# A change to a kernel

A Trainium2 kernel in raw Bass. Each change is traced through the code before it is run; then its result is given, and at the end why.

## The inputs

From the reference program:

~~~python
D_MODEL = 1024
BATCH = 1
SEQ = 256
DEPTH = 4
CHUNK = 64
N_MIXERS = 3
ALPHA = (2.0 * DEPTH) ** 0.25
BETA = (8.0 * DEPTH) ** -0.25
LN_EPS = 1e-5
RMS_EPS = 1e-5
N_SSD_LAYERS = (DEPTH + 2) // 3
N_SWA_LAYERS = (DEPTH + 1) // 3
N_CA_LAYERS = DEPTH // 3
SSD_D_INNER = 2 * D_MODEL
SSD_HEAD_DIM = 64
SSD_N_HEADS = SSD_D_INNER // SSD_HEAD_DIM
SSD_N_GROUPS = 4
SSD_HEADS_PER_GROUP = SSD_N_HEADS // SSD_N_GROUPS
SSD_D_STATE = 128
SSD_CONV = 4
SSD_CONV_DIM = SSD_D_INNER + 2 * SSD_N_GROUPS * SSD_D_STATE
SSD_IN_DIM = SSD_D_INNER + SSD_CONV_DIM + SSD_N_HEADS
SWA_N_HEADS = 16
SWA_N_KV_HEADS = 4
SWA_HEAD_DIM = D_MODEL // SWA_N_HEADS
SWA_GROUP = SWA_N_HEADS // SWA_N_KV_HEADS
SWA_WINDOW = 128
SWA_BAND_CHUNKS = SWA_WINDOW // CHUNK
SWA_IN_DIM = (SWA_N_HEADS + 2 * SWA_N_KV_HEADS) * SWA_HEAD_DIM
CA_N_HEADS = 16
CA_HEAD_DIM = D_MODEL // CA_N_HEADS
CA_PREV_CHUNKS = 8
CA_BAND = (CA_PREV_CHUNKS + 1) * CHUNK
CA_REL_CLIP = 128
MOE_N_EXPERTS = 16
~~~

The reference program's inputs, by name, type and shape:

~~~text
x: float32 [1, 256, 1024]
ssd_w_in: float32 [2, 1024, 5152]
ssd_conv_w: float32 [2, 4, 3072]
ssd_conv_b: float32 [2, 3072]
ssd_dt_bias: float32 [2, 32]
ssd_a_log: float32 [2, 32]
ssd_d_skip: float32 [2, 32]
ssd_norm_w: float32 [2, 2048]
ssd_w_out: float32 [2, 2048, 1024]
swa_w_in: float32 [1, 1024, 1536]
swa_sinks: float32 [1, 16]
swa_w_out: float32 [1, 1024, 1024]
ca_w_in: float32 [1, 1024, 3072]
ca_rel_bias: float32 [1, 16, 192]
ca_w_out: float32 [1, 1024, 1024]
router_w: float32 [1024, 16]
router_bias: float32 [16]
moe_w_gate: float32 [4, 16, 1024, 256]
moe_w_up: float32 [4, 16, 1024, 256]
moe_w_down: float32 [4, 16, 256, 1024]
ln_mix_g: float32 [4, 1024]
ln_mix_b: float32 [4, 1024]
ln_ffn_g: float32 [4, 1024]
ln_ffn_b: float32 [4, 1024]
~~~

## The kernel

This version passes the check below. Parts that the changes do not touch are left out, as marked.

~~~python
from contextlib import ExitStack
import concourse.bass as bass
from concourse import mybir
F32 = mybir.dt.float32
BF16 = mybir.dt.bfloat16
F32R = mybir.dt.float32r
I32 = mybir.dt.int32
ALU = mybir.AluOpType
ACT = mybir.ActivationFunctionType
AX = mybir.AxisListType
P = 128
D = 1024
# ... lines 13 to 34 left out
NE = 16
# ... lines 36 to 42 left out
SLOT_BANKS = (2, 3, 1)
# ... lines 44 to 64 left out
def trunk(nc, a, out):
    ctx = ExitStack()
    with ctx:
# ... lines 68 to 111 left out
        slot_tok = mb("slot_tok", [P, NE, T], BF16)
# ... lines 113 to 170 left out
        ps = [ctx.enter_context(nc.psum_tensor(f"ps{i}", [P, 512], F32)) for i in range(8)]
# ... lines 172 to 174 left out
        S = {n: sem(n) for n in (
            "consts", "par_in", "w_dt_in", "par_rows_d", "par_ps", "par_sb", "a_exp", "a_ps", "a_sb", "rt_in", "x_in",
            "xt_ps", "xt_sb", "v_ready", "xt_hi", "xt_lo", "proj_free", "lngb_in", "tile_used", "tile_hi", "tile_lo", "lhs_hi", "lhs_lo", "pos_ps", "nwin_sb", "disp_sb", "xhi_sb", "xlo_sb", "pro_ps", "fill_ps", "fill_sb", "tok_a", "tok_v", "gates_ps", "gates_hl", "gs_sb", "win_done", "posm_sb", "zeroed",
# ... lines 178 to 231 left out
        def down_half(t, half):
            return t.rearrange("p (f n) -> p f n", f=FT)[:, :, half * 512:half * 512 + 512]
# ... lines 234 to 328 left out
        def _(pe):
# ... lines 330 to 356 left out
            def project_out(L, n_ct, ready):
                for ct in range(n_ct):
# ... lines 359 to 361 left out
                    for tt in range(TT):
                        tok = slice(tt * P, tt * P + P)
                        for half in range(2):
                            c = slice(half * 512, half * 512 + 512)
                            for n, (part, w) in enumerate(((0, tile_hi), (0, tile_lo), (1, tile_hi))):
                                t = pe.matmul(ps[4 + 2 * tt + half][:, :], lhs_parts[:, ct % LB, part, tok], w[:, ct % 2, c],
# ... lines 368 to 531 left out
            def moe(L, g):
# ... lines 533 to 587 left out
                def down(gw, o, e):
# ... lines 589 to 591 left out
                    for half in range(2):
                        pe.wait_ge(S["down_hi"], 2 * E + half + 1)
                        pe.wait_ge(S["down_lo"], 2 * E + half + 1)
                        for f in range(FT):
                            for m, w in enumerate((w_hi[2], w_lo[2])):
                                c = f * D + half * 512
                                t = pe.matmul(ps[1 + half][:, :], hi_lo_h[:, f, :, :].rearrange("p m c -> p (m c)"), w[:, c:c + 512],
                                              start=f == 0 and m == 0, stop=f == FT - 1 and m == 1)
                        t.then_inc(S["yp_ps"], 1)
                def combine(gw, o, e):
                    E = gw * NE + o + (E0 + e)
                    pe.wait_ge(S["sel_tok"], E + 1)
                    for half in range(2):
                        pe.wait_ge(S["ylo_sb"], 2 * E + half + 1)
                        for tt in range(TT):
                            for y in (y_hi, y_lo):
                                t = pe.matmul(ps[4 + 2 * tt + half][:, :], sel[:, e % 2, tt * P:tt * P + P],
                                              y[:, e % 2, half * 512:half * 512 + 512], start=False, stop=False,
                                              skip_group_check=True)
                    t.then_inc(S["comb_ps"], 1)
                def slots(gw):
# ... lines 613 to 619 left out
                    for q in range(NE // 2):
                        if q >= 3:
                            pe.wait_ge(S["tok_v" if (q - 3) % 2 else "tok_a"], gw * 4 + ((q - 3) // 2 + 1))
                        elif q == 2:
                            pe.wait_ge(S["gs_sb"], gw + 1)
                        for r in range(2):
                            for tt in range(TT):
                                t = pe.matmul(ps[SLOT_BANKS[q % 3]][:, r * T + tt * P:r * T + tt * P + P], disp[:, tt, 2 * q + r, :],
                                              ident_r[:, :], start=True, stop=True)
                        t.then_inc(S["pro_ps"], 1)
                    pe.wait_ge(S["tok_a"], gw * 4 + 4)
                    pe.wait_ge(S["tok_v"], gw * 4 + 4)
# ... lines 632 to 677 left out
        def _(act):
# ... lines 679 to 688 left out
            def xt_evac(n):
                for kp in range(4):
                    act.wait_ge(S["xt_ps"], 4 * n + kp + 1)
                    x_t = ps[kp][:, :].rearrange("p (a t) -> p a t", a=2)
                    act.activation(xT[:, 2 * kp:2 * kp + 2, :], x_t, ACT.Copy).then_inc(S["xt_sb"], 1)
                    if n % 2 == 0:
                        act.activation(xt_parts[:, 0, 2 * kp:2 * kp + 2, :], x_t, ACT.Copy).then_inc(S["xt_hi"], 1)
            def tile_high(L, i):
# ... lines 697 to 700 left out
                act.activation(hi, w, ACT.Copy).then_inc(S["tile_hi"], 1)
            def lhs_high(L, lhs, ct, ready, at):
# ... lines 703 to 705 left out
                act.activation(lhs_parts[:, ct % LB, 0, :], lhs[:, ct, :], ACT.Copy).then_inc(S["lhs_hi"], 1)
# ... lines 707 to 710 left out
            def ssd(L):
# ... lines 712 to 731 left out
                for n in range(12):
# ... lines 733 to 740 left out
                    act.activation(xbc[:, s:s + 2, 3:259], ps[(pg0 + n) % 4][:, :].rearrange("p (a t) -> p a t", a=2),
                                   ACT.Copy).then_inc(S["proj_free"], 1)
# ... lines 743 to 779 left out
            def attention(L):
# ... lines 781 to 788 left out
                for n in range(4):
                    tile_high(L, 2 * n + 2)
                    tile_high(L, 2 * n + 3)
                    act.wait_ge(*projected(L, n))
                    act.activation(qT[:, 2 * n:2 * n + 2, :], ps[(pg0 + n) % 4][:, :].rearrange("p (a t) -> p a t", a=2),
                                   ACT.Copy, scale=scale).then_inc(S["proj_free"], 1)
                if kind == SWA:
                    tile_high(L, 10)
                    tile_high(L, 11)
                    act.wait_ge(*projected(L, 4))
                    bank = ps[(pg0 + 4) % 4]
                    for g in range(KVH):
                        src = bank[DH * (g % 2):DH * (g % 2) + DH, (g // 2) * T:(g // 2) * T + T]
                        for half in range(2):
                            ins = act.activation(kT[DH * half:DH * half + DH, g, :], src, ACT.Copy)
                            if g == KVH - 1 and half == 1:
                                ins.then_inc(S["proj_free"], 1)
                    nv = 5
                else:
                    for n in range(4, 8):
                        tile_high(L, 2 * n + 2)
                        tile_high(L, 2 * n + 3)
                        act.wait_ge(*projected(L, n))
                        act.activation(kT[:, 2 * n - 8:2 * n - 6, :],
                                       ps[(pg0 + n) % 4][:, :].rearrange("p (a t) -> p a t", a=2),
                                       ACT.Copy).then_inc(S["proj_free"], 1)
                    nv = 8
                for n in range(nv, N_IN[kind]):
                    act.wait_ge(*projected(L, n))
                    c = 256 * (n - nv)
                    act.activation(v[:, :, c:c + 256], ps[(pg0 + n) % 4][:, :].rearrange("p (a t) -> p a t", a=2),
                                   ACT.Copy).then_inc(S["proj_free"], 1)
                for h in range(AH):
                    act.wait_ge(S["max_sb"], AH * m + h + 1)
                    b = h % 2
                    act.activation(lg[:, b, 0:P], lg[:, b, 0:P], ACT.Exp, bias=hst[:, b, 0:1],
                                   accum_out=hst[:, b, 2:3])
                    if kind == SWA:
                        act.activation(hst[:, b, 4:6], hst[:, b, 0:2], ACT.Exp, bias=sinks[:, h:h + 1])
                    act.activation(lg[:, b, P:SC], lg[:, b, P:SC], ACT.Exp, bias=hst[:, b, 1:2],
                                   accum_out=hst[:, b, 3:4]).then_inc(S["exp_sb"], 1)
                    act.wait_ge(S["pt_ps"], AH * m + h + 1)
                    if h >= 2:
                        act.wait_ge(S["o_ps"], AH * m + h - 1)
                    act.activation(pT[:, b, :], ps[2 + b][:, 0:SC], ACT.Copy).then_inc(S["pt_sb"], 1)
                    if h % 4 == 3:
                        act.wait_ge(S["o_ps"], AH * m + h + 1)
                        c = h // 4
                        act.activation(oT[:, 2 * c:2 * c + 2, :], ps[4 + c][:, :].rearrange("p (a t) -> p a t", a=2),
                                       ACT.Copy).then_inc(S["o_sb"], 1)
                for ct in range(3):
                    lhs_high(L, oT, ct, "o_sb", 4 * m + ct // 2 + 1)
                for ct in range(8):
                    if ct + 2 < 8:
                        tile_high(L, 2 * N_SPLIT[KINDS[L]] + ct + 2)
                    if ct + 3 < 8:
                        lhs_high(L, oT, ct + 3, "o_sb", 4 * m + (ct + 3) // 2 + 1)
            def gate_high(gw, o, e):
                act.wait_ge(loaded_moe[e * UPE % RING], landed_moe(gw, o, e, 0))
                for s in range(2):
                    c = slice(s * UW // 2, (s + 1) * UW // 2)
                    act.wait_ge(S["gate_used"], (gw * NE + o) * 2 + (2 * (E0 + e) + s - 1))
                    act.activation(w_hi[0][:, c], ring[:, e * UPE % RING, c], ACT.Copy).then_inc(S["gate_hi"], 1)
            def down_high(gw, o, e, half):
                act.wait_ge(loaded_moe[(e * UPE + 2) % RING], landed_moe(gw, o, e, 2))
                act.wait_ge(S["yp_ps"], (gw * NE + o) * 2 + (2 * (E0 + e) + half - 1))
                act.activation(down_half(w_hi[2][:, :], half), down_half(ring[:, (e * UPE + 2) % RING, :], half), ACT.Copy)\
                    .then_inc(S["down_hi"], 1)
            def moe(L, g):
                act.activation(x_hi[:, :, :], x[:, :, :], ACT.Copy).then_inc(S["xhi_sb"], 1)
                act.wait_ge(S["rt_ps"], L + 1)
                act.activation(rt[:, 1, :, :], ps[4][:, 0:TT * NE].rearrange("p (a e) -> p a e", a=TT), ACT.Exp,
                               scale=-1.0).then_inc(S["rt_exp"], 1)
                act.wait_ge(S["nwin_sb"], L + 1)
                g1 = act.snap(g + act.value_load(nwin[0:1, 0:1], min_val=1, max_val=T // CAP))
                def fill_evac(gw, o, n, buf, kp, bank):
                    act.wait_ge(S["fill_ps"], gw * FILLS + o * 2 + (n + 1))
                    act.activation(xg[:, buf, 2 * kp:2 * kp + 2, :, :].rearrange("p k e c -> p (k e c)"),
                                   ps[bank][:, :], ACT.Copy).then_inc(S["fill_sb"], 1)
                def step(gw, o, e):
                    E = gw * NE + o + (E0 + e)
                    if e + 1 < NE:
                        gate_high(gw, o, e + 1)
# ... lines 872 to 883 stand in the diff
                            act.wait_ge(S["tok_a"], gw * 4 + 4)
                            act.wait_ge(S["tok_v"], gw * 4 + 4)
                        act.activation(sel[:, (e - 1) % 2, :].unsqueeze(1), slot_tok[:, bass.ds(o + (e - 1), 1), :], ACT.Copy)\
                            .then_inc(S["sel_tok"], 1)
                    for half in range(2):
                        if 1 <= e <= NE:
                            c = slice(half * 512, half * 512 + 512)
                            act.wait_ge(S["yp_ps"], 2 * E + (half - 1))
                            act.activation(y_hi[:, (e - 1) % 2, c], ps[1 + half][:, :], ACT.Copy).then_inc(S["yhi_sb"], 1)
# ... lines 893 to 898 stand in the diff
                        if e < NE - PAIR:
                            fill_evac(gw, o, 4 + 2 * e + r, (e // PAIR + 1) % 2, 2 * (e % PAIR) + r, 3)
                        if r == 0 and e < NE:
                            act.wait_ge(S["ht_ps"], E + 1)
                            act.activation(hi_lo_h[:, :, 0, :], ps[0][:, 0:FT * CAP].rearrange("p (f c) -> p f c", f=FT),
                                           ACT.Copy).then_inc(S["hth_sb"], 1)
                with act.Fori(g, g1) as gw:
                    with act.If(gw > g):
                        gate_high(gw, 0, 0)
                    for kp in range(4):
                        fill_evac(gw, 0, kp, 0, kp, kp)
                    for e in range(PEEL):
                        step(gw, 0, e)
                    with act.Fori(0, (NE - 2 * PEEL) // BODY) as i:
                        o = i * BODY
                        for e in range(PEEL, PEEL + BODY):
                            step(gw, o, e)
                    for e in range(NE - PEEL, NE + 1):
                        step(gw, 0, e)
                return g1
            for name, n in (("gate_hi", 2), ("down_hi", 2), ("fold_sb", 1), ("sil_sb", 1), ("hth_sb", 1), ("yhi_sb", 2),
                            ("sel_tok", 1)):
                act.nop().then_inc(S[name], E0 * n)
            xt_evac(0)
            act.wait_ge(S["par_in"], 16 * 8)
            act.activation(a_row[0:1, :, :], a_row[0:1, :, :], ACT.Exp).then_inc(S["a_exp"], 1)
            g = 0
            for L in range(DEPTH):
                if KINDS[L] == SSD:
                    ssd(L)
                else:
                    attention(L)
                norm(2 * L)
                gate_high(g, 0, 0)
                xt_evac(2 * L + 1)
                g = moe(L, g)
                norm(2 * L + 1)
                if L < DEPTH - 1:
                    xt_evac(2 * L + 2)
        @block.vector
        def _(dve):
            steps = [0]
            def link(ins):
                steps[0] += 1
                ins.then_inc(S["dve_step"], 1)
                dve.wait_ge(S["dve_step"], steps[0])
            dve.wait_ge(S["consts"], 7)
            for to, of in ((ident_r, ident[:, :]), (ones_r, ones[:, :]), (triu_r, triu[:, 0:P])):
                dve.tensor_copy(to[:, :], of).then_inc(S["zeroed"], 1)
            for n in range(2):
                dve.tensor_copy(pick[n * NH:n * NH + NH, :], ident[0:NH, 0:NH]).then_inc(S["zeroed"], 1)
            dve.memset(zero[:, :].bitcast(F32), 0.0).then_inc(S["zeroed"], 1)
            dve.wait_ge(S["par_in"], 16 * 8)
            dve.wait_ge(S["pool_step"], 1)
            for j in range(2):
                dve.tensor_copy(par_rows[0:CT_X, j, 1, :].rearrange("c (r q) -> c r q", r=2),
                                d_rows[:, j, :].unsqueeze(2).to_broadcast([CT_X, 2, DH])).then_inc(S["par_rows_d"], 1)
            def xt_low(L):
                for kp in range(4):
                    k = slice(2 * kp, 2 * kp + 2)
                    dve.wait_ge(S["xt_hi"], 4 * L + kp + 1)
                    dve.tensor_tensor(xt_parts[:, 1, k, :], xT[:, k, :], xt_parts[:, 0, k, :].bitcast(F32), ALU.subtract)\
                        .then_inc(S["xt_lo"], 1)
            def tile_low(L, i):
                _, w, hi, lo = tile_of(L, i)
                dve.wait_ge(S["tile_hi"], tile0(L) + i + 1)
                dve.tensor_tensor(lo, w, hi.bitcast(F32), ALU.subtract).then_inc(S["tile_lo"], 1)
            def lhs_low(L, lhs, ct):
                dve.wait_ge(S["lhs_hi"], lhs0(L) + ct + 1)
                dve.tensor_tensor(lhs_parts[:, ct % LB, 1, :], lhs[:, ct, :], lhs_parts[:, ct % LB, 0, :].bitcast(F32),
                                  ALU.subtract).then_inc(S["lhs_lo"], 1)
            def norm(n):
                if n == 0:
                    dve.wait_ge(S["x_in"], 16)
                def residual(tt):
                    for half in range(2):
                        c = slice(half * 512, half * 512 + 512)
                        dve.scalar_tensor_tensor(x[:, tt, c], x[:, tt, c], ALPHA, ps[4 + 2 * tt + half][:, :],
                                                 ALU.mult, ALU.add).then_inc(S["res_done"], 1)
                def statistics(tt):
                    for half in range(2):
                        c = slice(half * 512, half * 512 + 512)
                        dve.wait_ge(S["res_done"], 4 * n + 2 * tt + half + 1)
                        ins = dve.bn_stats(st[:, tt, half, :], x[:, tt, c])
# ... lines 983 to 1179 left out
                                      ALU.subtract).then_inc(S[("gate_lo", "up_lo")[n]], 1)
            def up_high(gw, o, e):
                dve.wait_ge(loaded_moe[(e * UPE + 1) % RING], landed_moe(gw, o, e, 1))
                for s in range(2):
                    c = slice(s * UW // 2, (s + 1) * UW // 2)
                    dve.wait_ge(S["up_used"], (gw * NE + o) * 2 + (2 * (E0 + e) + s - 1))
                    dve.tensor_copy(w_hi[1][:, c], ring[:, (e * UPE + 1) % RING, c]).then_inc(S["up_hi"], 1)
            def moe(L, g):
                R = lambda n: rt[:, n, :, :]
                small = lambda n, w: rt[:, n, :, :].rearrange("p a e -> p (a e)")[:, 0:TT * w].rearrange("p (a e) -> p a e", e=w)
                low(g, 0, 0, 0)
                up_high(g, 0, 0)
                low(g, 0, 0, 1)
                dve.wait_ge(S["xhi_sb"], L + 1)
                dve.tensor_tensor(x_lo[:, :, :], x[:, :, :], x_hi[:, :, :].bitcast(F32), ALU.subtract).then_inc(S["xlo_sb"], 1)
                dve.wait_ge(S["rt_exp"], L + 1)
                link(dve.tensor_scalar(R(1), R(1), 1.0, None, ALU.add))
                link(dve.reciprocal(R(2), R(1)))
                if L == 0:
                    dve.wait_ge(S["rt_in"], 16 * 3)
                link(dve.tensor_tensor(R(3), R(2), rt_bias[:, :].unsqueeze(1).to_broadcast([P, TT, NE]), ALU.add))
                g4 = rt[:, 3, :, :].rearrange("p a (g e) -> p (a g) e", e=4)
                pairs = rt[:, 4:7, :, :].rearrange("p n a e -> p (n a e)")[:, 0:48].rearrange("p (g e) -> p g e", e=6)
                dve.tensor_tensor(pairs[:, :, 0:2], g4[:, :, 0:2], g4[:, :, 2:4], ALU.add)
                dve.tensor_tensor(pairs[:, :, 2:4], g4[:, :, 0:2], g4[:, :, 3:1:-1], ALU.add)
                link(dve.tensor_tensor(pairs[:, :, 4:6], g4[:, :, 0:4:2], g4[:, :, 1:4:2], ALU.add))
                gs = small(7, 4)
                link(dve.tensor_reduce(gs.rearrange("p a g -> p (a g)"), pairs, AX.X, ALU.max))
                m1 = rt[:, 8, 0, :]
                def one_hot(dst, src, w, tmp, c):
                    rk = rank[:, NE - w:NE].unsqueeze(1).to_broadcast([P, TT, w])
                    link(dve.tensor_reduce(m1[:, c:c + TT], src, AX.X, ALU.max))
                    link(dve.tensor_tensor(dst, src, m1[:, c:c + TT].unsqueeze(2).to_broadcast([P, TT, w]), ALU.is_equal))
                    link(dve.tensor_tensor(tmp, dst, rk, ALU.mult))
                    link(dve.tensor_reduce(m1[:, c + TT:c + 2 * TT], tmp, AX.X, ALU.max))
                    link(dve.tensor_tensor(dst, tmp, m1[:, c + TT:c + 2 * TT].unsqueeze(2).to_broadcast([P, TT, w]), ALU.is_equal))
                best = small(9, 4)
                one_hot(best, gs, 4, small(10, 4), 0)
                link(dve.tensor_scalar(small(11, 4), best, 1.0, -NEG, ALU.subtract, ALU.mult))
                selm = R(12)
                link(dve.tensor_tensor(selm.rearrange("p a (g e) -> p (a g) e", e=4), g4,
                                       small(11, 4).rearrange("p a g -> p (a g)").unsqueeze(2).to_broadcast([P, TT * 4, 4]), ALU.add))
                one_hot(R(13), selm, NE, R(14), 4)
                link(dve.scalar_tensor_tensor(R(15), R(13), 4.0 * NEG, selm, ALU.mult, ALU.add))
                one_hot(R(16), R(15), NE, R(14), 8)
                dve.tensor_tensor(chosen[:, :, :], R(13), R(16), ALU.add).then_inc(S["sel_sb"], 1)
                dve.wait_ge(S["sel_sb"], L + 1)
                link(dve.tensor_tensor(R(17), chosen[:, :, :].bitcast(F32), R(2), ALU.mult))
                link(dve.tensor_reduce(m1[:, 12:12 + TT], R(17), AX.X, ALU.add))
                link(dve.reciprocal(m1[:, 14:14 + TT], m1[:, 12:12 + TT]))
                link(dve.tensor_tensor(R(0), R(17), m1[:, 14:14 + TT].unsqueeze(2).to_broadcast([P, TT, NE]), ALU.mult))
                link(dve.tensor_copy(gates[:, :, :, 0], R(0)))
                dve.tensor_tensor(gates[:, :, :, 1], R(0), gates[:, :, :, 0].bitcast(F32), ALU.subtract).then_inc(S["gates_hl"], 1)
                dve.wait_ge(S["pos_ps"], L + 1)
                link(dve.tensor_tensor(posm[:, :, :], ps[5][:, 0:TT * NE].rearrange("p (a e) -> p a e", a=TT),
                                       chosen[:, :, :].bitcast(F32), ALU.mult))
                link(dve.tensor_reduce(m1[0:1, 12:13], ps[5][0:1, 2 * NE:3 * NE], AX.X, ALU.max))
                dve.tensor_scalar(posm[:, :, :], posm[:, :, :], -1.0, None, ALU.add).then_inc(S["posm_sb"], 1)
                link(dve.tensor_scalar(m1[0:1, 13:14], m1[0:1, 12:13], CAP + 0.5, 1.0, ALU.is_gt, ALU.add))
                for n in range(2, T // CAP):
                    link(dve.scalar_tensor_tensor(m1[0:1, 13:14], m1[0:1, 12:13], n * CAP + 0.5, m1[0:1, 13:14],
                                                  ALU.is_gt, ALU.add))
                dve.tensor_copy(nwin[0:1, 0:1], m1[0:1, 13:14]).then_inc(S["nwin_sb"], 1)
                dve.wait_ge(S["nwin_sb"], L + 1)
                dve.wait_ge(S["posm_sb"], L + 1)
                g1 = dve.snap(g + dve.value_load(nwin[0:1, 0:1], min_val=1, max_val=T // CAP))
                def y_low(gw, o, e, half):
                    E = gw * NE + o + (E0 + e)
                    c = slice(half * 512, half * 512 + 512)
                    dve.wait_ge(S["yhi_sb"], 2 * E + half + 1)
                    dve.tensor_tensor(y_lo[:, e % 2, c], ps[1 + half][:, :], y_hi[:, e % 2, c].bitcast(F32), ALU.subtract)\
                        .then_inc(S["ylo_sb"], 1)
                def step(gw, o, e):
                    E = gw * NE + o + (E0 + e)
                    if e + 1 < NE:
                        low(gw, o, e + 1, 0)
                    if e < NE:
                        dve.wait_ge(S["fold_sb"], E + 1)
                        dve.tensor_tensor(gu[:, :], ps[0][0:CAP, :], fold[:, :], ALU.add).then_inc(S["sum_sb"], 1)
                    if e == 0:
# ... lines 1260 to 1269 stand in the diff
                    if e < NE:
# ... lines 1271 to 1276 stand in the diff
                        up_high(gw, o, e + 1)
                    if e < NE:
                        dve.wait_ge(S["hth_sb"], E + 1)
                        dve.tensor_tensor(hi_lo_h[:, :, 1, :], ps[0][:, 0:FT * CAP].rearrange("p (f c) -> p f c", f=FT),
                                          hi_lo_h[:, :, 0, :].bitcast(F32), ALU.subtract).then_inc(S["htl_sb"], 1)
                    if e + 1 < NE:
                        low(gw, o, e + 1, 1)
                def one_hot_slots(experts):
                    n = experts.stop - experts.start
                    dve.tensor_tensor(disp[:, :, experts, :],
                                      posm[:, :, experts].unsqueeze(3).to_broadcast([P, TT, n, 2 * CAP]),
                                      iota_c[:, :].unsqueeze(1).unsqueeze(1).to_broadcast([P, TT, n, 2 * CAP]), ALU.is_equal)\
                        .then_inc(S["disp_sb"], 1)
                with dve.Fori(g, g1) as gw:
                    dve.wait_ge(S["comb_ps"], gw * NE + E0)
                    one_hot_slots(slice(0, PAIR))
                    one_hot_slots(slice(PAIR, NE))
                    with dve.If(gw > g):
                        low(gw, 0, 0, 0)
                        up_high(gw, 0, 0)
                        low(gw, 0, 0, 1)
                    dve.wait_ge(S["disp_sb"], gw * 2 + 2)
                    dve.tensor_scalar(posm[:, :, :], posm[:, :, :], -float(CAP), None, ALU.add).then_inc(S["win_done"], 1)
                    dve.wait_ge(S["win_done"], gw + 1)
                    for e in range(PEEL):
                        step(gw, 0, e)
                    with dve.Fori(0, (NE - 2 * PEEL) // BODY) as i:
                        o = i * BODY
                        for e in range(PEEL, PEEL + BODY):
                            step(gw, o, e)
                    for e in range(NE - PEEL, NE + 1):
                        step(gw, 0, e)
                return g1
            for name, n in (("up_hi", 2), ("gate_lo", 2), ("up_lo", 2), ("sum_sb", 1), ("htl_sb", 1), ("ylo_sb", 2)):
                dve.nop().then_inc(S[name], E0 * n)
            dve.nop().then_inc(S["h_sb"], E0 - 1)
            g = 0
            for L in range(DEPTH):
                if KINDS[L] == SSD:
                    ssd(L)
                else:
                    attention(L)
                dve.wait_ge(S["tile_used"], tile0(L + 1))
                norm(2 * L)
                g = moe(L, g)
                dve.wait_ge(S["comb_ps"], g * NE + E0)
                norm(2 * L + 1)
        @block.gpsimd
        def _(pool):
            pool.dma_start(x[:], a["x"][0].rearrange("(t p) d -> p t d", p=P)).then_inc(S["x_in"], 16)
            pool.dma_start(w_rt[:, :, :], a["router_w"].rearrange("(p k) e -> p k e", k=KT)).then_inc(S["rt_in"], 16)
            pool.dma_start(rt_bias[:, :], a["router_bias"].rearrange("(o e) -> o e", o=1).to_broadcast([P, NE])).then_inc(S["rt_in"], 16)
            pool.dma_start(sinks[:, :], a["swa_sinks"].to_broadcast([P, AH])).then_inc(S["rt_in"], 16)
            pool.memset(par_rows[:, :, 1, :], 0.0).then_inc(S["pool_step"], 1)
            pool.memset(ident[:, :], 0.0).then_inc(S["consts"], 1)
            pool.memset(ones[:, :], 1.0).then_inc(S["consts"], 1)
            pool.memset(triu[:, :], 1.0).then_inc(S["consts"], 1)
            pool.wait_ge(S["consts"], 3)
            pool.affine_select(out=ident[:, :], in_=ident[:, :], compare_op=ALU.not_equal, fill=1.0, base=0,
                               pattern=[[-1, P]], channel_multiplier=1).then_inc(S["consts"], 1)
            pool.affine_select(out=triu[:, :], in_=triu[:, :], compare_op=ALU.is_ge, fill=0.0, base=0,
                               pattern=[[1, T]], channel_multiplier=-1).then_inc(S["consts"], 1)
            pool.iota(iota_c[:, :], pattern=[[0, 2], [1, CAP]], base=0, channel_multiplier=0, allow_small_or_imprecise_dtypes=True).then_inc(S["consts"], 1)
            pool.iota(rank[:, :], pattern=[[-1, NE]], base=NE, channel_multiplier=0, allow_small_or_imprecise_dtypes=True).then_inc(S["consts"], 1)
            def gains(n):
                if n > 0:
                    pool.wait_ge(S["ln_done"], TT * n)
                g, b = ("ln_mix_g", "ln_mix_b") if n % 2 == 0 else ("ln_ffn_g", "ln_ffn_b")
                for i, w in enumerate((g, b)):
                    pool.dma_start(ln_gb[:, i, :], a[w][n // 2:n // 2 + 1, :].to_broadcast([P, D])).then_inc(S["lngb_in"], 16)
            def ssd(L):
                j = occ[L]
                for h in range(NH):
                    pool.wait_ge(S["dec_sb"], j * NH + h + 1)
                    pool.wait_ge(S["cb_sb"], NG * (j + 1))
                    if h >= HB:
                        pool.wait_ge(S["y_ps"], j * NH + h - HB + 1)
                    pool.tensor_tensor(mm_[:, h % HB, :], dec[:, h % HB, :], cbm[:, h // HPG, :], ALU.mult)\
                        .then_inc(S["m_sb"], 1)
            def mask(rows, b, cols, at):
# ... lines 1357 to 1379 left out
            def moe(L, g):
                pool.wait_ge(S["nwin_sb"], L + 1)
                g1 = pool.snap(g + pool.value_load(nwin[0:1, 0:1], min_val=1, max_val=T // CAP))
                with pool.Fori(g, g1) as gw:
                    with pool.Fori(0, NE // BODY) as i:
                        for b in range(BODY):
                            for half in range(2):
                                pool.wait_ge(S["down_hi"], (gw * NE + i * BODY) * 2 + (2 * (E0 + b) + half + 1))
                                w, hi, lo = (down_half(t, half)
# ... lines 1389 to 1423 left out
~~~

## The check

Each version is built for the chip and then run in the instruction-level simulator with its race detector on. The run must end, and the outputs must be finite and agree with the reference within bounds. A version can fail by a data race, a semaphore race, a deadlock, NaN or inf, wrong values, a read of memory that it has not written, or a refusal by the build. The simulator fills memory that was never written with NaN and refuses most reads of bytes that still belong to an earlier tile. The race detector takes semaphore waits and drains, with what follows from them, as order. Queue order serves between TensorE's matmuls and transposes, except in the row-tile case below; on another engine it does not order a compute instruction's write after an earlier compute instruction's read, whatever the distance. It also counts as data races, when nothing orders them, two engines on one PSUM bank and 32-partition quadrant, reads included; two matmuls from different row tiles of one tiling mode into one bank and quadrant; and two Pool instructions in which different Q7 cores both read or both write the same 16 partitions, the cores being counted from each operand's start partition. A wait on an engine's compute instruction covers its earlier compute instructions. Most reads of SBUF or PSUM bytes last written under another tensor's name are refused, padding included.

## Change 1, to the kernel above

~~~diff
--- before.py
+++ after.py
@@ -872,12 +872,6 @@
                     if e < NE:
                         act.wait_ge(S["up_used"], 2 * E + 2)
                         act.activation(fold[:, :], ps[0][CAP:P, :], ACT.Copy).then_inc(S["fold_sb"], 1)
-                    if e == 0:
-                        for q in range(0, NE // 2, 2):
-                            act.wait_ge(S["pro_ps"], gw * (NE // 2) + (q + 1))
-                            act.activation(slot_tok[:, 2 * q:2 * q + 2, :],
-                                           ps[SLOT_BANKS[q % 3]][:, :].rearrange("p (e t) -> p e t", e=2), ACT.Copy)\
-                                .then_inc(S["tok_a"], 1)
                     if 1 <= e <= NE:
                         act.wait_ge(S["comb_ps"], E - 2)
                         if e == 1:
@@ -893,6 +887,12 @@
                         if half == 0 and e < NE:
                             act.wait_ge(S["sum_sb"], E + 1)
                             act.activation(sil[:, :], gu[:, 0:FF], ACT.Silu).then_inc(S["sil_sb"], 1)
+                        if half == 0 and e == 0:
+                            for q in range(0, NE // 2, 2):
+                                act.wait_ge(S["pro_ps"], gw * (NE // 2) + (q + 1))
+                                act.activation(slot_tok[:, 2 * q:2 * q + 2, :],
+                                               ps[SLOT_BANKS[q % 3]][:, :].rearrange("p (e t) -> p e t", e=2), ACT.Copy)\
+                                    .then_inc(S["tok_a"], 1)
                     for r in range(2):
                         if e < NE:
                             down_high(gw, o, e, r)
@@ -1260,10 +1260,6 @@
                         dve.wait_ge(S["gates_ps"], gw + 1)
                         dve.tensor_reduce(gate_slot[:, :], ps[1][:, 0:2 * NE].rearrange("p (e m) -> p e m", m=2), AX.X, ALU.add)\
                             .then_inc(S["gs_sb"], 1)
-                        for q in range(1, NE // 2, 2):
-                            dve.wait_ge(S["pro_ps"], gw * (NE // 2) + (q + 1))
-                            dve.tensor_copy(slot_tok[:, 2 * q:2 * q + 2, :],
-                                            ps[SLOT_BANKS[q % 3]][:, :].rearrange("p (e t) -> p e t", e=2)).then_inc(S["tok_v"], 1)
                         dve.wait_ge(S["gs_sb"], gw + 1)
                     if e >= 1:
                         y_low(gw, o, e - 1, 0)
@@ -1271,6 +1267,11 @@
                         dve.wait_ge(S["sil_sb"], E + 1)
                         dve.scalar_tensor_tensor(hbuf[:, :], sil[:, :], gate_slot[0:CAP, bass.ds(o + e, 1)],
                                                  gu[:, FF:2 * FF], ALU.mult, ALU.mult).then_inc(S["h_sb"], 1)
+                    if e == 0:
+                        for q in range(1, NE // 2, 2):
+                            dve.wait_ge(S["pro_ps"], gw * (NE // 2) + (q + 1))
+                            dve.tensor_copy(slot_tok[:, 2 * q:2 * q + 2, :],
+                                            ps[SLOT_BANKS[q % 3]][:, :].rearrange("p (e t) -> p e t", e=2)).then_inc(S["tok_v"], 1)
                     if e >= 1:
                         y_low(gw, o, e - 1, 1)
                     if e + 1 < NE:
~~~

### Trace

1. The diff, in order.
   - ACT hunk 1 removes, at `e == 0`, the four even-q copies from banks `SLOT_BANKS[q % 3]` to `slot_tok`, which wait on `pro_ps` and increment `tok_a`.
   - ACT hunk 2 adds the same loop at `half == 0 and e == 0`, after the Silu (`sil_sb`).
   - DVE hunk 1 removes the four odd-q copies (`tok_v`) between the `gate_slot` reduce and the `gs_sb` wait.
   - DVE hunk 2 adds them after the `hbuf` product (`h_sb`), before the up_high stage.

2. Values at gw = 0. ACT takes q = 0, 2, 4, 6 with `pro_ps` waits 1, 3, 5, 7, on banks 2, 1, 3, 2. DVE takes q = 1, 3, 5, 7 with waits 2, 4, 6, 8, on banks 3, 2, 1, 3. Each semaphore gains 4. At gw = 1 the waits are 9 to 16, and PE expects `gw * 4 + ...`. Counts and placement, once per window, are kept.

3. Can PE now overwrite a bank still being read? PE waits before q = 3 for `tok_a` 1 (q = 0, bank 2), q = 4 for `tok_v` 1 (q = 1, bank 3), q = 5 for `tok_a` 2 (q = 2, bank 1), q = 6 for `tok_v` 2 (q = 3, bank 2), and q = 7 for `tok_a` 3 (q = 4, bank 3). Before q = 2 it waits for `gs_sb`, and the reduce of `ps[1]` still precedes that. Every reuse follows its reader's increment. ACT and DVE meet on a bank only through this chain: DVE's q = 3 read of bank 2 needs PE's q = 3 write, hence `tok_a` 1.

4. Can the new order form a cycle? ACT's Silu waits `sum_sb`; DVE's sum waits `fold_sb`; ACT's fold waits `up_used`. The fold and the sum already stood ahead of the copies, so PE had to reach gate/up of expert 0 without the complete token evacuation. The Silu adds only ACT waiting for that sum. DVE's product adds only `sil_sb`, which ACT issues before its first `pro_ps` wait, plus `gs_sb`, DVE's own increment. Nothing there awaits `tok_a` or `tok_v`.

5. PE's call order around `slots` is left out. Could it place the h transposes where the move hurts? In the old code DVE issued h(0) only after q = 7, so PE had to finish issuing all eight slot groups before any wait for h(0) could clear. With the same PE stream, q = 7 does not need h(0). Releasing `h_sb` earlier cannot stall it. Likewise ACT's `ht_ps` wait and `fill_evac` in bank 3 remain after the `tok_a` copies, as before.

6. Does a lost implied order matter? Formerly `sil_sb` covered ACT's copies and `h_sb` covered DVE's. Now they do not. PE ends `slots` with `tok_a` and `tok_v` at `gw * 4 + 4`, so later PE writes to banks 1, 2 and 3 are ordered directly. DVE after `sil_sb` touches `sil`, `gu`, `gate_slot`, `hbuf`, then copies disjoint `slot_tok` columns: experts 2, 3, then 6, 7, and so on, against ACT's 0, 1, then 4, 5.

7. `gate_slot` read after write on DVE: the Trainium skill's VectorE page says queue order is no protection. The diff keeps `dve.wait_ge(S["gs_sb"], gw + 1)` straight after the reduce, ahead of the product. Protected.

8. `gu`, `sil` and `hbuf` reuse. The Silu waits for `sum_sb` E+1, which covers DVE's preceding product. The sum waits for `fold_sb` E+1, which covers ACT's earlier `hth_sb` copy, which waited for `ht_ps`. At e = 1 this still passes through PE's consumption of h(0). The moved copies touch none of these buffers.

9. `slot_tok` reads: at e = 1 ACT waits `tok_a` and `tok_v` at `gw * 4 + 4` before the `sel` copy. Later trips, e = 2 to 16, lie behind it. For the write in the next window, the copy waits for that window's `pro_ps`; DVE had waited `comb_ps` at `gw * NE + E0` before starting, and PE's combine had waited `sel_tok`, so last-window ACT reads are covered for DVE and, via `disp_sb` dependent slot products, for ACT. The move is later than before, never earlier.

10. Operands are unchanged: ACT and DVE read fp32 PSUM and write BF16 SBUF. No space changes.

11. The riskiest points are PE's slot loop under delayed evacuation and the early h(0). The first closes on `pe.wait_ge(S["tok_v" if (q - 3) % 2 else "tok_a"], ...)` and the second on the retained `gs_sb` wait. The forecast is a pass, with small doubt from PE's omitted schedule.

Verdict before the run: it passes the check (chance of passing: 93 in 100).

### Result

The version passed the check.

## Why change 1 passed

A near version deadlocked:

~~~text
DeadlockException: Deadlock detected!
simulate(): machine quiescent with 25 timeline(s) still parked — deadlock:
  core 0 I-10768: parked on SemWait { wait: SyncWait { sync_type: semaphore, id: 141, ant_name: Some("fill_ps"), wait_mode: sem_ge_reg, wait_value: None, wait_reg: Some("Activation_tmp_10765") }, receive_overhead_ns: 8 }
  core 0 I-14465: parked on SemWait { wait: SyncWait { sync_type: semaphore, id: 140, ant_name: Some("pro_ps"), wait_mode: sem_ge_reg, wait_value: None, wait_reg: Some("DVE_tmp_14462") }, receive_overhead_ns: 7 }
[cut]
~~~

From that version to this one:

~~~diff
--- before.py
+++ after.py
@@ -888,10 +888,10 @@
                             act.wait_ge(S["sum_sb"], E + 1)
                             act.activation(sil[:, :], gu[:, 0:FF], ACT.Silu).then_inc(S["sil_sb"], 1)
-                    if half == 0 and e == 0:
-                        for q in range(0, NE // 2, 2):
-                            act.wait_ge(S["pro_ps"], gw * (NE // 2) + (q + 1))
-                            act.activation(slot_tok[:, 2 * q:2 * q + 2, :],
-                                           ps[SLOT_BANKS[q % 3]][:, :].rearrange("p (e t) -> p e t", e=2), ACT.Copy)\
-                                .then_inc(S["tok_a"], 1)
+                        if half == 0 and e == 0:
+                            for q in range(0, NE // 2, 2):
+                                act.wait_ge(S["pro_ps"], gw * (NE // 2) + (q + 1))
+                                act.activation(slot_tok[:, 2 * q:2 * q + 2, :],
+                                               ps[SLOT_BANKS[q % 3]][:, :].rearrange("p (e t) -> p e t", e=2), ACT.Copy)\
+                                    .then_inc(S["tok_a"], 1)
                     for r in range(2):
                         if e < NE:
~~~

The easiest place to break is the guard `if half == 0 and e == 0:`. The copies run only if it sits inside `for half in range(2):`, where `half` takes the value 0.

In the near version the guard stood level with that loop and ran after it. By the Python code `half` was then 1, so ACT's four copies were never emitted and `tok_a` got no increments from them. PE waits for `tok_a` at `gw * 4 + 1` before slot group q = 3, so `pro_ps` stops at 3 in the first window. DVE's q = 1 copy needs 2 and proceeds; its q = 3 copy needs 4. That likely is the DVE park on `pro_ps`. ACT, having skipped the copies, likely reaches `fill_evac` and parks on `fill_ps`. The message names the semaphores, not the trip.

Here the guard is inside the loop, so four increments return per window. The moved copies wait only on `pro_ps`. The Silu now ahead of them needs `sum_sb`, and DVE's sum already stood before its copies. The product needs `sil_sb`, issued before ACT's first copy, and `gs_sb`, whose wait stays. Bank reuse remains ordered by PE's `tok_a`, `tok_v` and `gs_sb` waits.

On a chip. No chip run of this version is shown, and a pass in the simulator leaves that open.

The trace in hindsight. The forecast was right. Steps 3 and 4 decided it: each bank reuse follows its reader's increment, and the waits now ahead of the copies need neither `tok_a` nor `tok_v`. The trace did not test the nesting of the `half` guard, the point where the near version failed. Step 5 rested on the left-out PE call order and step 9 partly on an unprinted PE wait for `disp_sb`; the pass settles for the simulator that neither causes a deadlock or a reported race.

To carry over. When a block that feeds a semaphore is moved under a guard on a loop variable, check that it sits inside that loop and count its increments against the consumer's waits; then check that no wait now ahead of it depends on those increments.
